# A change to a kernel

A Trainium2 kernel in raw Bass. Each change is traced through the code before it is run; then its result is given, and at the end why.

## The inputs

From the reference program:

~~~python
D_MODEL = 1024
BATCH = 1
SEQ = 512
DEPTH = 1
CHUNK = 64
N_META = 16
N_HEADS = 8
HEAD_DIM = 64
V_HEAD_DIM = 2 * HEAD_DIM
ATT_QK = N_HEADS * 2 * HEAD_DIM
ATT_V = N_HEADS * V_HEAD_DIM
CONV_CH = D_MODEL
CONV_K = 31
D_FF = 2816
FFN_CONV_K = 3
QB = 128
NEG_INF = -1e30
IN_COLS = 2 * ATT_QK + ATT_V + 2 * CONV_CH + 2 * D_MODEL
DEPTH_2 = 2
EXPAND = 2
D_MIX = EXPAND * D_MODEL
D_CONV = D_MIX // 2
D_RET = D_MIX - D_CONV
CONV_GROUPS = 8
CONV_K_2 = 3
RET_HEADS = 8
RET_HEAD_DIM = D_RET // RET_HEADS
CHUNK_2 = 128
ROPE_BASE = 10000.0
NORM_EPS = 1e-6
IN_COLS_2 = 4 * D_CONV + 4 * D_RET
_drawn_inputs = setup_inputs
def setup_inputs(seed=0):
    out = dict(first_inputs(seed))
    for name, value in second_inputs(seed + 1).items():
        if name != "x":
            out[name + "_2"] = value
    return out
def setup_inputs(seed=0):
    import zlib
    import numpy as np
    out = dict(_drawn_inputs(seed))
    spreads = {}
    factors = {'conv_ln_b': 3.718}
    for name, (base, spread) in spreads.items():
        noise = np.random.default_rng([zlib.crc32(name.encode()), seed]).standard_normal(out[name].shape)
        drawn = base * np.exp(spread * noise) if base else spread * noise
        out[name] = __import__('jax').numpy.asarray(drawn.astype(out[name].dtype))
    for name, factor in factors.items():
        out[name] = (out[name] * factor).astype(out[name].dtype)
    return out
~~~

## The kernel

This version passes the check below. Parts that the changes do not touch are left out, as marked.

~~~python
import concourse.bass as bass
from concourse import mybir
from contextlib import ExitStack
P = 128
D = 1024
KT = D // P
SEQ = 512
META = 16
T1 = META + SEQ
ROW = 576
LOW = 256
HIGH = T1 - LOW
CW = 256
NQT = SEQ // P
# ... lines 15 to 22 left out
LAYERS = 2
# ... lines 24 to 36 left out
C_DW, C_FW = 0, 256
C_FB = C_FW + 132
C_SUB = C_FB + 44
C_V = 512
V_CB, V_LW, V_LB, V_MIX, V_FFN, V_PRE, V_ADD = [C_V + 8 * n for n in range(6)] + [C_V + 56]
# ... lines 42 to 48 stand in the diff
G_TAPS = 10
A_TAPS = TAPS - G_TAPS
def build(nc, io, out):
    fp32, f32r, i32 = mybir.dt.float32, mybir.dt.float32r, mybir.dt.int32
    ALU, ACT, AX = mybir.AluOpType, mybir.ActivationFunctionType, mybir.AxisListType
# ... lines 54 to 62 left out
    with ctx:
# ... lines 64 to 72 left out
        ident = sb("ident", [P, P])
        ones = sb("ones", [P, 1])
        ssum = sb("ssum", [P, T1])
        sq = sb("sq", [P, 2, T1])
        nf = sb("nf", [P, 2, T1])
        rb = sb("rb", [P, 2, T1])
        var = sb("var", [P, 10])
        pw = sb("pw", [P, 10])
# ... lines 81 to 84 left out
        es = sb("es", [P, 2, 4])
# ... lines 86 to 88 left out
        pp2 = sb("pp2", [P, 8])
        head_ms = sb("head_ms", [P, 8])
# ... lines 91 to 93 left out
        with area:
# ... lines 95 to 100 left out
            with ExitStack() as a:
# ... lines 102 to 109 left out
                with ExitStack() as c:
                    z = sb("z", [P, 4, FPAD + T1], fp32, c)
                    zy = sb("zy", [P, 4, T1], fp32, c)
                    outs = sb("outs", [P, 2, D], fp32, c)
# ... lines 114 to 122 left out
        with ExitStack() as c:
            s_hi = sb("s_hi", [P, KT, SEQ], f32r, c)
            s_lo = sb("s_lo", [P, KT, SEQ], f32r, c)
# ... lines 126 to 131 left out
            with ExitStack() as r:
                rk = sb("rk", [P, 2, SEQ], fp32, r)
                rq = sb("rq", [P, 2, SEQ], fp32, r)
                rv = sb("rv", [P, NQT, CW], fp32, r)
                st = sb("st", [P, SEQ + 384 + 256 + 128], fp32, r)
# ... lines 137 to 139 left out
                cy = sb("cy", [P, 2, SEQ], fp32, r)
                cz = sb("cz", [P, 2, SEQ], fp32, r)
        with ExitStack() as c:
            ob = sb("ob", [P, KT, SEQ], fp32, c)
        at, atm = nf[:, 0, 0:NQT * P], nf[0:META, 1, 0:P]
# ... lines 145 to 150 stand in the diff
        raw_full = [sem(f"raw_full{j}") for j in range(2)]
        hi_full = [sem(f"hi_full{j}") for j in range(2)]
        lo_full = [sem(f"lo_full{j}") for j in range(2)]
        acc_full = [sem(f"acc_full{j}") for j in range(2)]
        evac = [sem(f"evac{j}") for j in range(2)]
        ld_x = [sem(f"ld_x{q}") for q in range(NQT + 1)]
        stored = [sem(f"stored{j}") for j in range(2)]
        s = {n: sem(n) for n in (
            "h_zero pp hv pwh rp2 cbr z_silu cz_silu o_sc obw ld_vec ld_freq xsq_full xsums ld_par "
            "ld_small const_done pads_done pt_full pt_done x_full x_done lam_p lam_s lam_e lam_d "
            "lam_full lam_done pos_f pos_full pos_done trig_s trig_done h_full sq_full ss_full st_sum "
            "st_var st_pow st_bc rb_full nf_full nh_full n_full conv mean_sum mean_all mean_bc "
            "mean_full xc_full t_full su_full uh_full ul_full s_full s_max e_full sm a_full at_psum "
# ... lines 164 to 170 stand in the diff
            def load(j, b, src, first=False, kt=KT):
                if not first:
                    sp.wait_ge(ld_x[0], 16)
                    sp.wait_ge(lo_full[j], b)
                sp.dma_start(raw[j][:, 0:kt, :], src).then_inc(raw_full[j], 16)
# ... lines 176 to 231 left out
        def _(pool):
            pool.memset(ident[:, :], 0.0).then_inc(s["const_done"], 1)
# ... lines 234 to 251 left out
            def power(r, cols):
                pool.wait_ge(s["st_var"], r + 1)
                pool.tensor_tensor(pw[:, 0:cols], var[:, 0:cols], minus_half[:, 0:cols],
                                   ALU.pow).then_inc(s["st_pow"], 1)
# ... lines 256 to 267 left out
            for half in range(2):
                for jj in range(2):
                    pool.wait_ge(evac[jj], 2 * B_LAY - 1 + 2 * half)
                pool.memset(h[:, half * 4:half * 4 + 4, META:], 0.0).then_inc(s["h_zero"], 1)
            with pool.Fori(0, LAYERS) as l:
                power(l * LAY_ST + ST_LAY, 4)
                power(l * LAY_ST + ST_LAY + 1, 4)
                pool.wait_ge(s["st_pow"], l * LAY_ST + ST_LAY + 2)
                for hh in range(2):
                    pool.tensor_tensor(pp2[:, 4 * hh:4 * hh + 4], pw[:, 0:4], pw[:, 0:4], ALU.mult).then_inc(s["pp"], 1)
                    pool.tensor_copy(pp[:, 4 * hh:4 * hh + 4], pw[:, 0:4]).then_inc(s["pp"], 1)
                with pool.Fori(0, 4) as i:
                    pool.wait_ge(s["st_var"], l * LAY_ST + i + ST_LAY + 3)
                    pool.tensor_tensor(pw[:, 0:8], var[:, 0:8], minus_half[:, 0:8], ALU.pow).then_inc(s["pwh"], 1)
                    pool.wait_ge(s["pwh"], l * 4 + i + 1)
                    pool.wait_ge(s["pp"], l * 4 + 4)
                    pool.tensor_tensor(pw[:, 0:8], pw[:, 0:8], pp[:, :], ALU.mult).then_inc(s["st_pow"], 1)
            power(ST_END, 4)
        @block.tensor
        def _(pe):
            def tile(j, jj, f, b, x_hi_, x_lo_, width, kt=KT, k0=0, start=True, stop=True,
                     ready=None, part=None):
                ks = range(kt) if part is None else part
                if ks[0] == 0:
                    if jj == 0:
                        pe.wait_ge(lo_full[j], b + 1)
                    if start:
                        pe.wait_ge(evac[jj], f + 1)
                pieces = [(0, 0, width, 0)] if width <= 512 else [(0, 0, LOW, 512 - LOW), (1, LOW, HIGH, 0)]
                for k in ks:
                    if ready is not None:
                        pe.wait_ge(s[ready[0]], ready[1] + k + 1)
                    passes = ((w_hi, x_lo_), (w_hi, x_hi_), (w_lo, x_hi_))
                    for p, (w, x) in enumerate(passes):
                        for bank, c, n, at_ in pieces:
                            last = pe.matmul(acc[jj][:, bank, at_:at_ + n], w[j][:, k, jj * P:(jj + 1) * P],
                                             x[:, k0 + k, c:c + n],
                                             start=start and k == 0 and p == 0,
                                             stop=stop and k == kt - 1 and p == 2)
                return last
# ... lines 308 to 311 left out
            def chunk(j, b, f, x_hi_, x_lo_, width, kt=KT, ready=None, steps=None):
                for jj, ks in steps(kt) if steps else ((0, range(kt)), (1, range(kt))):
                    last = tile(j, jj, f, b, x_hi_, x_lo_, width, kt, ready=None if jj else ready, part=ks)
                    if ks[-1] == kt - 1:
                        last.then_inc(acc_full[jj], 1)
            def token_sums(r, srcs, last_col):
                blocks = [q * P for q in range(NQT)] + ([last_col] if last_col else [])
                for n, src in enumerate(srcs):
                    for q, c in enumerate(blocks):
                        last = pe.matmul(sc[:, 0, n * len(blocks) + q:n * len(blocks) + q + 1],
                                         src[:, c:c + P], ones[:, 0:1], start=True, stop=True)
                last.then_inc(s["st_sum"], 1)
            def broadcast(r, dsts, meta):
                pe.wait_ge(s["st_pow"], r + 1)
                nb = NQT + meta
                for n, dst in enumerate(dsts):
                    for q in range(NQT):
                        last = pe.matmul(dst[:, 0, q * P:(q + 1) * P],
                                         pw[:, n * nb + q:n * nb + q + 1].to_broadcast([P, P]),
                                         ident[:, :], start=True, stop=True)
                    if meta:
                        last = pe.matmul(dst[:, 1, 0:META],
                                         pw[:, n * nb + NQT:n * nb + NQT + 1].to_broadcast([P, P]),
                                         ident[:, P - META:P], start=True, stop=True)
                last.then_inc(s["st_bc"], 1)
            for j in range(2):
                pe.sem_inc(evac[j], 1)
            pe.wait_ge(s["const_done"], 4)
            for q in range(NQT + 1):
                dst = (sc, tr)[q % 2]
# ... lines 342 to 370 left out
            with pe.Fori(0, 4) as i:
                b1 = i * 2 + B_ATT + 1
                f1 = i * 4 + 2 * B_ATT + 2
                def v_block(q):
# ... lines 375 to 377 left out
                    if q % NQT == 0:
                        pe.wait_ge(evac[jj], f1 + 1)
                    c = META + q * P if q < NQT else 0
                    dst = acc[0][:, q // 2, (q % 2) * CW:(q % 2 + 1) * CW] if q < NQT else acc[1][0:META, 0, 0:CW]
# ... lines 382 to 385 left out
                    if q >= NQT - 1:
                        last.then_inc(acc_full[jj], 1)
                done = [0]
                def fill(n):
                    for x in range(done[0], done[0] + n):
                        c, jj, k = x // (2 * KT), x // KT % 2, x % KT
                        last = tile((1, 0, 1)[c], jj, f1 + 1 + c, b1 + (c + 1) // 2, n_hi, n_lo, T1, part=[k])
                        if k == KT - 1:
                            last.then_inc(acc_full[jj], 1)
                    done[0] += n
                unit0 = i * UNITS
                def scores(uu):
                    hh, kind = uu // 5, KINDS[uu % 5]
                    if kind is None:
                        pe.wait_ge(s["const_done"], 4)
                    if uu == 0:
                        pe.wait_ge(evac[0], f1 + 1)
                        pe.wait_ge(evac[1], f1 + 1)
# ... lines 404 to 421 left out
                def turn(uu):
                    kind = KINDS[uu % 5]
                    a = e[:, uu % 2, 0]
                    m = META if kind is None else P
                    if kind is None:
                        pe.wait_ge(s["const_done"], 4)
                    pe.wait_ge(s["a_full"], unit0 + uu + 1)
                    if uu % 5 == 3:
                        pe.wait_ge(s["e_full"], unit0 + uu + 2)
                    if uu > 0:
                        pe.wait_ge(s["o_full"], unit0 + uu)
                    last = pe.transpose(tr[0:META, 1, P:P + m], a[0:m, 0:META], ident[0:m, 0:m])
                    for q in range(0 if kind is None else kind + 1):
                        last = pe.transpose(tr[:, 0, q * P:(q + 1) * P], a[:, META + q * P:META + (q + 1) * P],
                                            ident[:, :])
                    last.then_inc(s["at_psum"], 1)
                def weigh(uu):
                    hh, kind = uu // 5, KINDS[uu % 5]
                    m = META if kind is None else P
                    hc = slice(hh * P, (hh + 1) * P)
                    if uu == 0:
                        pe.wait_ge(evac[0], f1 + 2)
                        pe.wait_ge(evac[1], f1 + 2)
# ... lines 445 to 451 left out
                pe.wait_ge(s["rb_full"], i + ST_HEADS)
# ... lines 453 to 480 left out
            def g_conv(a, b):
                for x in range(a, b):
                    j, jj, k = x // (2 * KT), x // KT % 2, x % KT
                    last = tile(j, jj, 2 * B_CO - 2 + j, B_CO - 1, n_hi, n_lo, T1, part=[k])
                    if k == KT - 1:
                        last.then_inc(acc_full[jj], 1)
            pe.wait_ge(s["rb_full"], ST_HEADS + 4)
# ... lines 488 to 493 left out
            for q in range(NQT + 1):
                dst = tr[:, 0, q * P:(q + 1) * P] if q < NQT else tr[:, 1, 0:META]
                rhs = ident[:, :] if q < NQT else ident[:, P - META:P]
                last = pe.matmul(dst, var[:, q:q + 1].to_broadcast([P, P]), rhs, start=True, stop=True)
# ... lines 498 to 500 left out
            token_sums(ST_LN, [ssum], T1 - P)
            g_conv(17, 24)
            pe.wait_ge(s["mean_full"], 1)
            broadcast(ST_LN, [tr], 1)
            g_conv(24, 32)
            with pe.Fori(0, 2) as i:
                for j in range(2):
                    chunk(j, i + B_CO, i * 2 + 2 * B_CO + j, n_hi, n_lo, T1,
                          ready=("ul_full", 0) if j == 0 else None, steps=None if j else steps_in_turn)
            with pe.Fori(0, 2) as i:
                for j in range(2):
                    chunk(j, i + B_WO, i * 2 + 2 * B_WO + j, m_hi, m_lo, T1,
                          ready=("m_done", 0) if j == 0 else None, steps=None if j else steps_last_late)
            pe.wait_ge(s["ss_full"], 2 * KT)
            token_sums(ST_FFN, [ssum], T1 - P)
            broadcast(ST_FFN, [tr], 1)
            def feed_forward(b0, f0, g0, n, kt):
                with pe.Fori(0, n) as i:
                    for j in range(2):
                        chunk(j, i + b0, i * 2 + f0 + j, n_hi, n_lo, T1, ready=("n_full", KT) if j == 0 else None,
                              steps=None if j else steps_in_turn)
                with pe.Fori(0, 2) as i:
                    for j in range(2):
                        chunk(j, i + (b0 + n), i * 2 + (f0 + 2 * n) + j, m_hi, m_lo, SEQ, kt,
# ... lines 525 to 528 left out
            pe.matmul(sc[:, 0, 0:SEQ], ones[0:1, 0:1].to_broadcast([1, P]), sin[0:1, :], start=True,
                      stop=True).then_inc(s["pos_full"], 1)
            feed_forward(B_FF + 2 * FF_B, 2 * (B_FF + 2 * FF_B), 2 * KT, 3, FT - 2 * KT)
            pe.wait_ge(s["pos_done"], 1)
            with pe.Fori(0, LAYERS) as l:
# ... lines 534 to 539 stand in the diff
                tile(0, 0, f_l, b_l, s_hi, s_lo, SEQ, ready=("n_full", l * KT + 2 * KT)).then_inc(acc_full[0], 1)
                tile(0, 1, f_l, b_l, s_hi, s_lo, SEQ, part=range(0, 6))
                pe.wait_ge(s["ss_full"], l * (2 * KT) + 4 * KT)
                token_sums(None, [ssum], 0)
                tile(0, 1, f_l, b_l, s_hi, s_lo, SEQ, part=range(6, KT)).then_inc(acc_full[1], 1)
                tile(1, 0, f_l + 1, b_l, s_hi, s_lo, SEQ).then_inc(acc_full[0], 1)
                broadcast(st_l + 1, [tr], 0)
                tile(1, 1, f_l + 1, b_l, s_hi, s_lo, SEQ).then_inc(acc_full[1], 1)
                with pe.Fori(0, 4) as i:
                    b1, f1 = b_l + i * 2, f_l + i * 4
                    hd0 = l * 8 + i * 2
                    pe.wait_ge(lo_full[0], b1 + 2)
                    for q in range(NQT):
                        jj = q // 2
                        if q % 2 == 0:
                            pe.wait_ge(evac[jj], f1 + 3)
                        for k in range(KT):
                            for p, (x, w) in enumerate(((s_lo, w_hi), (s_hi, w_hi), (s_hi, w_lo))):
# ... lines 558 to 560 left out
                        if q % 2:
                            last.then_inc(acc_full[jj], 1)
                    def z_steps(a, b):
                        for x in range(a, b):
                            last = tile(1, x // KT, f1 + 3, b1 + 1, s_hi, s_lo, SEQ, part=[x % KT])
                            if x % KT == KT - 1:
                                last.then_inc(acc_full[x // KT], 1)
# ... lines 568 to 574 stand in the diff
                            w = SEQ - kb * P
                            dst = scores_at(kb)
                            last = pe.matmul(dst, rk[:, hh, kb * P:(kb + 1) * P], rq[:, hh, kb * P:SEQ],
# ... lines 578 to 609 stand in the diff
                        chunk(n % 2, b1 + n // 2, f1 + n, s_hi, s_lo, SEQ)
                for n in range(2):
                    chunk(n, b_l + 15, f_l + 30 + n, s_hi, s_lo, SEQ)
                with pe.Fori(0, 4) as i:
                    b1, f1 = b_l + i + 16, f_l + i + 32
# ... lines 615 to 617 left out
                    last.then_inc(s["wo_half"], 1)
                    for jj in range(2):
                        tile(1, jj, f1, b1, x_hi, x_lo, SEQ, k0=8, start=False,
                             ready=("ret_done", l * 8) if jj == 0 else None).then_inc(acc_full[jj], 1)
            pe.wait_ge(s["ss_full"], (2 * LAYERS + 3) * KT)
            token_sums(None, [ssum], 0)
            pe.wait_ge(s["obw"], KT)
            pe.wait_ge(s["st_var"], ST_END + 1)
            for q in range(NQT):
                if q >= 2:
                    pe.wait_ge(s["o_cp"], q - 1)
                for dst, src, c in ((tr if q % 2 else acc[0], ob, 0), (sc if q % 2 else acc[1], h, META)):
                    for t in range(KT):
                        last = pe.transpose(dst[:, t // 4, (t % 4) * P:(t % 4 + 1) * P],
                                            src[:, t, c + q * P:c + (q + 1) * P], ident[:, :])
# ... lines 633 to 638 left out
        def _(act):
            def hi(j, b, wait):
# ... lines 641 to 643 left out
                act.activation(w_hi[j][:, :, :], raw[j][:, :, :], ACT.Copy).then_inc(hi_full[j], 1)
            def hi_for(j, b, f):
                hi(j, b, (acc_full[1], f - 1))
            def copy_tile(jj, f, dst, func=ACT.Copy, scale=1.0, src=None):
                act.wait_ge(acc_full[jj], f + 1)
                act.activation(dst, pair(acc[jj]) if src is None else src, func, scale=scale).then_inc(evac[jj], 1)
            def square(n, t, src, wait, j=None, width=T1, first=False):
# ... lines 651 to 653 left out
                act.activation(sq[:, t % 2 if j is None else j, 0:width], src, ACT.Square).then_inc(s["sq_full"], 1)
            def rstd(r, srcs, meta):
                act.wait_ge(s["st_bc"], r + 1)
                for n, src in enumerate(srcs):
                    last = act.activation(rb[:, n, 0:SEQ], src[:, 0, :], ACT.Copy)
                    if meta:
                        last = act.activation(rb[:, n, SEQ:T1], src[:, 1, 0:META], ACT.Copy)
                last.then_inc(s["rb_full"], 1)
            def round_n(idx, width):
                for t in range(KT):
                    act.wait_ge(s["nf_full"], idx + (t + 1))
                    act.activation(n_hi[:, t, 0:width], nf[:, t % 2, 0:width], ACT.Copy).then_inc(s["nh_full"], 1)
            for n, name in enumerate(("lambda_q1", "lambda_k1", "lambda_q2", "lambda_k2")):
                act.dma_start(lam4[:, n * HD:(n + 1) * HD], io[name]).then_inc(s["ld_small"], 16)
            for q in range(NQT + 1):
# ... lines 669 to 672 left out
                act.activation((sq, nf)[q % 2].rearrange("p a n -> p (a n)")[:, 0:KT * n].rearrange("p (t n) -> p t n", n=n),
                               h[:, :, c:c + n], ACT.Square).then_inc(s["xsq_full"], 1)
            hi(0, 0, None)
            act.wait_ge(s["st_bc"], 1)
            act.activation(rb[:, 0, META:T1], tr[:, 0, :], ACT.Copy)
            act.activation(rb[:, 0, 0:META], tr[:, 1, 0:META], ACT.Copy).then_inc(s["rb_full"], 1)
# ... lines 679 to 682 left out
            act.activation(w_hi[1][:, :, :], raw[1][:, :, :], ACT.Copy).then_inc(hi_full[1], 1)
# ... lines 684 to 696 left out
            def heads(i, last):
# ... lines 698 to 715 left out
                def copy_at(uu):
# ... lines 717 to 722 left out
                    act.activation(atm[:, 0:m], tr[0:META, 1, P:P + m], ACT.Copy).then_inc(s["at_full"], 1)
                def copy_o(uu):
                    hh, kind = uu // 5, KINDS[uu % 5]
                    c, m = (0, META) if kind is None else (META + kind * P, P)
                    act.wait_ge(s["o_psum"], unit0 + uu + 1)
                    act.activation(one(oT[:, ds(i * 2 + hh, 1), c:c + m]), tr[:, 1, 0:m],
                                   ACT.Copy).then_inc(s["o_full"], 1)
# ... lines 730 to 759 left out
                for hh in range(2):
                    act.activation(sq[:, hh, :], one(oT[:, ds(i * 2 + hh, 1), :]), ACT.Square).then_inc(s["head_sq"], 1)
# ... lines 762 to 774 left out
            act.activation(rb[:, 1, SEQ:T1], tr[:, 1, 0:META], ACT.Copy).then_inc(s["mean_full"], 1)
# ... lines 776 to 781 left out
            for t in range(KT):
# ... lines 783 to 788 left out
                act.activation(n_hi[:, t, 0:T1], sq[:, t % 2, :], ACT.Copy).then_inc(s["uh_full"], 1)
            with act.Fori(0, 2) as i:
                for j in range(2):
                    f = i * 2 + 2 * B_CO + j
                    hi_for(1 - j, i + B_CO + j, f + 1)
                    for jj in range(2):
                        t = i * 4 + 2 * j + jj
                        act.wait_ge(s["m_full"], t + 1)
                        act.activation(one(m_hi[:, ds(t, 1), 0:T1]), nf[:, jj, :], ACT.Copy).then_inc(s["mh_full"], 1)
            def squares_of_h(i, b, f, n, nxt=True, src=h, width=T1):
                for j in range(2):
                    if j == 0 or nxt:
                        hi_for(1 - j, b + j, f + j + 1)
                    for jj in range(2):
                        t = i * 4 + 2 * j + jj
                        act.wait_ge(evac[jj], f + j + 2)
                        act.wait_ge(s["ss_full"], t + (n - 1))
                        act.activation(sq[:, jj, 0:width], one(src[:, ds(t, 1), :]), ACT.Square).then_inc(s["sq_full"], 1)
            with act.Fori(0, 2) as i:
                squares_of_h(i, i + B_WO, i * 2 + 2 * B_WO, KT)
            rstd(ST_FFN, [tr], 1)
            act.dma_start(cos[0:1, :].bitcast(i32), io["positions_2"]).then_inc(s["ld_pos"], 16)
            round_n(KT, T1)
            def up(b0, f0, g0, n):
                with act.Fori(0, n) as i:
                    f, tl = i * 2 + f0, i * 2 + g0
                    for j in range(2):
# ... lines 816 to 818 left out
                        for jj in range(2):
                            c = tl + (jj + j * FT)
                            act.wait_ge(evac[jj], f + j + 2)
# ... lines 822 to 828 left out
                    for jj in range(2):
                        act.wait_ge(s["g_full"], tl + jj + 1)
                        act.activation(one(m_hi[:, ds(i * 2 + jj, 1), 0:SEQ]), nf[:, jj, 0:SEQ], ACT.Copy).then_inc(s["gh_full"], 1)
# ... lines 832 to 840 left out
                squares_of_h(i, B_LAY - 2 + i, 2 * (B_LAY - 2 + i), 2 * KT, nxt=i == 0, src=ob, width=SEQ)
            act.wait_ge(s["trig_s"], 1)
            act.activation(cos[:, :], cos[:, :], ACT.Sin).then_inc(s["trig_done"], 1)
            act.activation(sin[:, :], sin[:, :], ACT.Sin, scale=freq[:, 1:2]).then_inc(s["trig_done"], 1)
# ... lines 845 to 861 stand in the diff
                    hd0 = l * 8 + i * 2
                    act.dma_start(decay[:, :, :], io["decay"][ds(i * 2, 2)].rearrange("h p n -> p h n")).then_inc(s["ld_decay"], 16)
                    hi_for(0, b1 + 1, f1 + 2)
                    hi_for(1, b1 + 1, f1 + 3)
# ... lines 866 to 882 stand in the diff
                        act.activation(one(x_hi[:, ds(i * 2 + 8 + hh, 1), :]), nf[:, hh, 0:SEQ],
                                       ACT.Copy).then_inc(s["reth_full"], 1)
                with act.Fori(0, 4) as i:
                    b1, f1 = b_l + i * 2 + 8, f_l + i * 4 + 16
                    tc = l * 8 + i * 2
                    hi_for(0, b1 + 1, f1 + 2)
                    for jj in range(2):
                        act.wait_ge(evac[jj], f1 + 3)
                        act.activation(cy[:, jj, :], cp[:, jj, FPAD:], ACT.Copy,
# ... lines 892 to 894 left out
                    for jj in range(2):
                        act.wait_ge(evac[jj], f1 + 5)
                        act.activation(cz[:, jj, :], cz[:, jj, :], ACT.Silu).then_inc(s["cz_silu"], 1)
                    hi_for(1, b1 + 2, f1 + 5)
                    for jj in range(2):
                        act.wait_ge(s["cm_full"], tc + jj + 1)
                        act.activation(one(x_hi[:, ds(i * 2 + jj, 1), :]), nf[:, jj, 0:SEQ],
                                       ACT.Copy).then_inc(s["ch_full"], 1)
                def project(i, nxt=True):
                    b1, f1 = b_l + i + 16, f_l + i + 32
                    if nxt:
                        hi(0, b1 + 1, (s["wo_half"], l * 4 + i + 1))
                    for jj in range(2):
                        act.wait_ge(acc_full[jj], f1 + 1)
                        act.wait_ge(s["ss_full"], l * (2 * KT) + i * 2 + (4 * KT + jj - 1))
                        act.activation(one(ob[:, ds(i * 2 + jj, 1), :]), acc[jj][:, 0, :], ACT.Copy)
                        act.activation(sq[:, jj, 0:SEQ], acc[jj][:, 0, :], ACT.Square).then_inc(evac[jj], 1)
                    if nxt:
                        hi(1, b1 + 1, (acc_full[1], f1 + 1))
# ... lines 914 to 916 left out
            act.wait_ge(s["st_pow"], ST_END + 1)
            for q in range(NQT):
# ... lines 919 to 921 left out
                act.activation(outs[:, q % 2, :].rearrange("p (a n) -> p a n", a=2), (tr if q % 2 else acc[0])[:, :, :],
                               ACT.Copy, scale=pw[:, q:q + 1]).then_inc(s["o_sc"], 1)
        @block.vector
        def _(dve):
            def lo(j, b):
                dve.wait_ge(hi_full[j], b + 1)
                dve.tensor_tensor(w_lo[j][:, :, :], raw[j][:, :, :], w_hi[j][:, :, :].bitcast(fp32),
                                  ALU.subtract).then_inc(lo_full[j], 1)
# ... lines 930 to 939 left out
            def mean_square(r, cols, scale, eps):
                dve.wait_ge(s["st_sum"], r + 1)
                dve.tensor_scalar(var[:, 0:cols], sc[:, 0, 0:cols], scale, eps, ALU.mult,
                                  ALU.add).then_inc(s["st_var"], 1)
            def normalise(r, idx, weight, c0, width):
                dve.wait_ge(s["rb_full"], r + 1)
# ... lines 946 to 982 left out
            dve.tensor_scalar(sub_w[:, :], par[:, C_SUB:C_SUB + 1], 0.5 * (1.0 - LAMBDA_INIT), None, ALU.mult).then_inc(s["prep"], 1)
# ... lines 984 to 986 left out
            def tap(t, k, before, first=False):
                src = one(u[:, ds(t, 1), k:k + T1])
                dst = one(y[:, ds(t, 1), :])
# ... lines 990 to 992 left out
                if first:
                    dve.tensor_scalar(dst, src, w, par[:, ds(t + V_CB, 1)], ALU.mult, ALU.add).then_inc(s["conv"], 1)
# ... lines 995 to 1012 left out
            dve.wait_ge(s["prep"], 1)
            def glu(i, taps):
                f = i * 2 + 2 * B_GLU
                lo(1, i + B_GLU)
                if taps:
                    for jj in range(2):
                        dve.wait_ge(evac[jj], f + 1)
# ... lines 1020 to 1023 left out
                for jj in range(2):
                    dve.wait_ge(acc_full[jj], f + 2)
                    dve.tensor_tensor(one(u[:, ds(i * 2 + jj, 1), PAD:]), pair(acc[jj]), sq[:, jj, :],
                                      ALU.mult).then_inc(evac[jj], 1)
# ... lines 1028 to 1031 left out
            for jj in range(2):
                dve.wait_ge(evac[jj], 2 * B_ATT + 1)
# ... lines 1034 to 1037 left out
            dve.tensor_copy(neg_lam[:, :], sc[:, 1, 0:1]).then_inc(s["lam_done"], 1)
            dve.wait_ge(s["lam_done"], 1)
            with dve.Fori(0, 4) as i:
# ... lines 1041 to 1100 left out
                dve.wait_ge(s["rb_full"], i + ST_HEADS + 1)
# ... lines 1102 to 1105 left out
                for hh in range(2):
                    o_t = one(oT[:, ds(i * 2 + hh, 1), :])
                    dve.wait_ge(evac[hh], f1 + 3)
                    dve.wait_ge(s["head_y"], i * 2 + hh + 1)
# ... lines 1110 to 1113 left out
            dve.tensor_scalar(var[:, 0:5], sc[:, 0, 0:5], 1.0 / D, None, ALU.mult).then_inc(s["mean_v"], 1)
# ... lines 1115 to 1117 left out
            for t in range(KT):
                dve.tensor_tensor(y[:, t, :], y[:, t, :], rb[:, 1, :], ALU.subtract).then_inc(s["xc_full"], 1)
# ... lines 1120 to 1124 left out
            dve.wait_ge(s["rb_full"], ST_LN + 1)
# ... lines 1126 to 1129 left out
            for t in range(KT):
                if t >= 2:
                    dve.wait_ge(s["su_full"], t - 1)
                dve.tensor_tensor(nf[:, t % 2, :], y[:, t, :], rb[:, 0, :], ALU.mult).then_inc(s["t_full"], 1)
# ... lines 1134 to 1138 left out
            with dve.Fori(0, 2) as i:
                for j in range(2):
                    f = i * 2 + 2 * B_CO + j
                    lo(1 - j, i + B_CO + j)
                    for jj in range(2):
                        t = i * 4 + 2 * j + jj
                        dve.wait_ge(acc_full[jj], f + 1)
                        dve.scalar_tensor_tensor(out=nf[:, jj, :], in0=one(ga[:, ds(t, 1), :]), scalar=1.0,
                                                 in1=pair(acc[jj]), op0=ALU.add, op1=ALU.mult).then_inc(evac[jj], 1)
                        dve.wait_ge(evac[jj], f + 2)
# ... lines 1149 to 1155 left out
            def add_to_h(i, b, f, n=None, nxt=True, c0=0):
                for j in range(2):
                    if j == 0 or nxt:
                        lo(1 - j, b + j)
                    for jj in range(2):
                        h_t = one(h[:, ds(i * 4 + 2 * j + jj, 1), c0:])
                        dve.wait_ge(acc_full[jj], f + j + 1)
                        dve.tensor_tensor(h_t, acc[jj][:, 0, :] if c0 else pair(acc[jj]), h_t, ALU.add).then_inc(evac[jj], 1)
# ... lines 1164 to 1174 left out
            def up(b0, g0, n):
                with dve.Fori(0, n) as i:
# ... lines 1177 to 1189 left out
                    for jj in range(2):
                        dve.wait_ge(s["ffs_full"], tl + jj + 1)
                        dve.wait_ge(s["ff"], tl * 4 + 7 + jj)
                        dve.tensor_tensor(nf[:, jj, 0:SEQ], zy[:, jj, META:], zy[:, 2 + jj, META:], ALU.mult).then_inc(s["g_full"], 1)
# ... lines 1194 to 1209 left out
            trig = [0]
            def t_step(ins):
                trig[0] += 1
                ins.then_inc(s["trig"], 1)
                dve.wait_ge(s["trig"], trig[0])
            dve.wait_ge(s["ld_freq"], 16)
            dve.tensor_scalar(ang, sc[:, 0, :], freq[:, 0:1], None, ALU.mult).then_inc(s["pos_done"], 1)
            dve.wait_ge(s["pos_done"], 1)
            for dst, turn in ((sin, 0.0), (cos, 0.25)):
                t_step(dve.tensor_scalar(kk, ang, 1.0 / TWO_PI, turn, ALU.mult, ALU.add))
                t_step(dve.tensor_scalar(kk, kk, ROUND, ROUND, ALU.add, ALU.subtract))
                t_step(dve.scalar_tensor_tensor(out=dst[:, :], in0=kk, scalar=-PI_1, in1=ang, op0=ALU.mult, op1=ALU.add))
                for part in (PI_2, PI_3):
                    t_step(dve.scalar_tensor_tensor(out=dst[:, :], in0=kk, scalar=-part, in1=dst[:, :], op0=ALU.mult,
                                                    op1=ALU.add))
                t_step(dve.tensor_scalar(dst[:, :], dst[:, :], turn * TWO_PI, PI_MAX, ALU.add, ALU.min))
                last = dve.tensor_scalar(dst[:, :], dst[:, :], -PI_MAX, None, ALU.max)
                if dst is sin:
# ... lines 1228 to 1230 left out
            for i in range(2):
                for j in range(2):
                    b, f = B_LAY - 2 + i, 2 * (B_LAY - 2 + i)
                    if i == 0 or j == 0:
                        lo(1 - j, b + j)
                    for jj in range(2):
                        t = i * 4 + 2 * j + jj
                        dve.wait_ge(acc_full[jj], f + j + 1)
                        dve.tensor_tensor(ob[:, t, :], acc[jj][:, 0, :], h[:, t, META:], ALU.add).then_inc(evac[jj], 1)
                    for jj in range(2):
                        t = i * 4 + 2 * j + jj
                        add_square(2 * KT, t, (s["sq_full"], t + 2 * KT + 1), jj, width=SEQ)
            dve.wait_ge(s["trig_done"], 2)
            with dve.Fori(0, LAYERS) as l:
                b_l = l * LAY_B + B_LAY
# ... lines 1246 to 1256 stand in the diff
                            dve.wait_ge(s["h_full"], l * KT + (t - 1))
                        dve.scalar_tensor_tensor(out=nf[:, t % 2, 0:SEQ], in0=ob[:, t, :],
                                                 scalar=par[:, ds(l * 8 + (V_ADD + t), 1)], in1=rb[:, 0, 0:SEQ],
                                                 op0=ALU.mult, op1=ALU.mult).then_inc(s["post"], 1)
                    if 1 <= t <= KT:
                        dve.wait_ge(s["post"], l * KT + t)
                        dve.tensor_tensor(h[:, t - 1, META:], h[:, t - 1, META:], nf[:, (t - 1) % 2, 0:SEQ],
                                          ALU.add).then_inc(s["h_full"], 1)
                    if t >= 2:
                        dve.wait_ge(s["nh_full"], l * KT + (2 * KT + t - 1))
                        dve.scalar_tensor_tensor(out=s_lo[:, t - 2, :], in0=h[:, t - 2, META:],
                                                 scalar=par[:, ds(l * 8 + (V_PRE + t - 2), 1)],
                                                 in1=s_hi[:, t - 2, :].bitcast(fp32), op0=ALU.mult,
                                                 op1=ALU.subtract).then_inc(s["n_full"], 1)
                for t in range(KT):
                    dve.wait_ge(s["sq_full"], l * KT + (3 * KT + t + 1))
# ... lines 1273 to 1279 stand in the diff
                    hd0 = l * 8 + i * 2
                    def rotate(jj, f, dst, before):
                        x, t2 = acc[jj], nf[:, jj, 0:SEQ]
                        if before is not None:
                            dve.wait_ge(s["qk_full"], before)
                        dve.wait_ge(acc_full[jj], f + 1)
                        dve.tensor_tensor(t2[HD:P], x[0:HD, 0, :], sin[0:HD, :], ALU.mult)
                        dve.tensor_tensor(t2[0:HD], x[HD:P, 0, :], sin[HD:P, :], ALU.mult)
                        dve.tensor_tensor(dst[:, jj, :], x[:, 0, :], cos[:, :], ALU.mult).then_inc(evac[jj], 1)
                        dve.wait_ge(evac[jj], f + 2)
                        dve.tensor_tensor(dst[:, jj, :], dst[:, jj, :], t2, ALU.add).then_inc(s["qk_full"], 1)
                    def decays(hh):
                        dve.wait_ge(s["st_psum"], hd0 + hh + 1)
                        if hh == 0:
                            dve.wait_ge(s["ld_decay"], l * 64 + i * 16 + 16)
                        else:
                            dve.wait_ge(s["ro_psum"], hd0 + 1)
                        c = 0
                        for kb in range(NQT):
                            w = SEQ - kb * P
                            src = scores_at(kb)
                            last = dve.scalar_tensor_tensor(out=st[:, c:c + w], in0=src, scalar=pp2[:, kb:kb + 1],
                                                            in1=decay[:, hh, 0:w], op0=ALU.mult, op1=ALU.mult)
                            c += w
                        last.then_inc(s["st_full"], 1)
                    for jj in range(2):
                        rotate(jj, f1, rq, None)
                    lo(0, b1 + 1)
                    for jj in range(2):
                        rotate(jj, f1 + 1, rk, l * 16 + i * 4 + jj + 1)
                    lo(1, b1 + 1)
                    def scale_z(jj):
                        dve.wait_ge(acc_full[jj], f1 + 4)
                        dve.tensor_tensor(rk[:, jj, :], acc[jj][:, 0, :], rp[:, :], ALU.mult).then_inc(evac[jj], 1)
                    dve.wait_ge(s["pp"], l * 4 + 4)
# ... lines 1315 to 1335 stand in the diff
                        dve.tensor_tensor(one(x_lo[:, x_t, :]), nf[:, jj, 0:SEQ], one(x_hi[:, x_t, :]).bitcast(fp32),
                                          ALU.subtract).then_inc(s["ret_done"], 1)
                    dve.wait_ge(s["ret_done"], hd0 + 2)
                start_sum(0)
                dve.memset(cp[:, :, 0:FPAD], 0.0).then_inc(s["cpad"], 1)
                dve.tensor_tensor(rb[:, 0, 0:SEQ], rp[:, :], rp[:, :], ALU.mult).then_inc(s["rp2"], 1)
                with dve.Fori(0, 4) as i:
# ... lines 1343 to 1345 left out
                    for jj in range(2):
                        dve.wait_ge(acc_full[jj], f1 + 1)
                        dve.tensor_tensor(cc[:, jj, :], acc[jj][:, 0, :], rb[:, 0, 0:SEQ], ALU.mult).then_inc(evac[jj], 1)
                    lo(0, b1 + 1)
                    for jj in range(2):
                        dve.wait_ge(evac[jj], f1 + 2)
                        dve.wait_ge(acc_full[jj], f1 + 2)
                        dve.tensor_tensor(cp[:, jj, FPAD:], acc[jj][:, 0, :], cc[:, jj, :], ALU.mult).then_inc(evac[jj], 1)
# ... lines 1354 to 1362 left out
                    lo(1, b1 + 1)
                    for jj in range(2):
                        dve.wait_ge(acc_full[jj], f1 + 3)
                        dve.wait_ge(s["cconv"], tc * 2 + 3 + jj)
                        dve.tensor_tensor(cy[:, jj, :], acc[jj][:, 0, :], cy[:, jj, :], ALU.mult).then_inc(evac[jj], 1)
                    for jj in range(2):
                        dve.wait_ge(evac[jj], f1 + 4)
                        dve.tensor_tensor(cy[:, jj, :], cy[:, jj, :], rp[:, :], ALU.mult).then_inc(s["cbr"], 1)
                    lo(0, b1 + 2)
                    for jj in range(2):
                        dve.wait_ge(acc_full[jj], f1 + 4)
                        dve.tensor_tensor(cz[:, jj, :], acc[jj][:, 0, :], rp[:, :], ALU.mult).then_inc(evac[jj], 1)
                    for jj in range(2):
                        dve.wait_ge(s["cz_silu"], tc + jj + 1)
                        dve.tensor_tensor(nf[:, jj, 0:SEQ], cy[:, jj, :], cz[:, jj, :], ALU.mult).then_inc(s["cm_full"], 1)
                    lo(1, b1 + 2)
                    for jj in range(2):
                        x_t = ds(i * 2 + jj, 1)
                        dve.wait_ge(s["ch_full"], tc + jj + 1)
                        dve.tensor_tensor(one(x_lo[:, x_t, :]), nf[:, jj, 0:SEQ], one(x_hi[:, x_t, :]).bitcast(fp32),
                                          ALU.subtract).then_inc(s["c_done"], 1)
                    dve.wait_ge(s["c_done"], tc + 2)
                def project(i, nxt=True):
                    b1, f1 = b_l + i + 16, f_l + i + 32
                    if nxt:
                        lo(0, b1 + 1)
                    for jj in range(2):
                        dve.wait_ge(evac[jj], f1 + 2)
                        dve.wait_ge(s["ss_full"], ss_l + i * 2 + (KT + jj))
                        dve.wait_ge(s["ss_zero"], l * 2 + 5)
                        dve.tensor_tensor(ssum[:, 0:SEQ], ssum[:, 0:SEQ], sq[:, jj, 0:SEQ], ALU.add).then_inc(s["ss_full"], 1)
                    if nxt:
                        lo(1, b1 + 1)
                with dve.Fori(0, 3) as i:
                    project(i)
                project(3, nxt=False)
            def weigh(a, b):
                for t in range(a, b):
# ... lines 1401 to 1407 stand in the diff
                rows_q = outs[:, q % 2, :].rearrange("p (a n) -> p a n", a=2)
                dve.tensor_tensor(rows_q, rows_q, (sc if q % 2 else acc[1])[:, :, :], ALU.add).then_inc(s["o_cp"], 1)
NAMES = ["x", "meta_tokens", "norm_mix_w", "w_in", "lambda_q1", "lambda_k1", "lambda_q2", "lambda_k2", "subln_w",
         "conv_dw_w", "conv_dw_b", "conv_ln_w", "conv_ln_b", "w_conv_out", "w_out", "norm_ffn_w", "w_up", "ffn_dw_w",
# ... lines 1412 to 1422 left out
def kernel(**inputs):
# ... lines 1424 to 1433 left out
    out = nc.dram_tensor("out_0", (1, SEQ, D), mybir.dt.float32, kind="ExternalOutput").ap()
# ... lines 1435 to 1437 left out
~~~

## The check

Each version is built for the chip and then run in the instruction-level simulator with its race detector on. The run must end, and the outputs must be finite and agree with the reference within bounds. A version can fail by a data race, a semaphore race, a deadlock, NaN or inf, wrong values, a read of memory that it has not written, or a refusal by the build. The simulator fills memory that was never written with NaN and refuses most reads of bytes that still belong to an earlier tile.

## Change 1, to the kernel above

~~~diff
--- before.py
+++ after.py
@@ -42,7 +42,9 @@
 C_C2 = C_V + 80
 ST_MIX, ST_HEADS, ST_LN, ST_FFN, ST_LAY = 0, 1, 5, 6, 7
 LAY_ST = 6
+LAY_BC = 2
 ST_END = ST_LAY + LAYERS * LAY_ST
+BC_END = ST_LAY + LAYERS * LAY_BC
 KINDS = [None, 0, 1, 2, 3]
 UNITS = 10
 SM_STEPS = 2 * (2 + 3 * 3 + 7)
@@ -145,6 +147,10 @@
         acc = [ctx.enter_context(nc.psum_tensor(f"acc{j}", [P, 2, 512], fp32)) for j in range(2)]
         sc = ctx.enter_context(nc.psum_tensor("sc", [P, 2, 512], fp32))
         tr = ctx.enter_context(nc.psum_tensor("tr", [P, 2, 512], fp32))
+        def st_at(kb):
+            return kb * SEQ - P * (kb * (kb - 1) // 2)
+        def ret_at(hh):
+            return tr[:, 1 - hh, :]
         def scores_at(kb):
             w = SEQ - kb * P
             return sc[:, kb, 0:w] if kb < 2 else tr[:, 0, (kb - 2) * 256:(kb - 2) * 256 + w]
@@ -164,7 +170,7 @@
             "at_full o_psum o_full head_sq head_y ya_full m_full mh_full m_done zy0_full ff ffs_full "
             "g_full gh_full gl_full qk_full st_psum st_full ro_psum ro_full ret ret_full reth_full "
             "ret_done cy0_full cconv cm_full ch_full c_done post ld_pos o_tr o_cp ss_zero mean_v "
-            "wo_half retm ld_decay trig cpad prep").split()}
+            "wo_half retm ld_decay trig cpad prep turned").split()}
         block = ctx.enter_context(nc.Block())
         @block.sync
         def _(sp):
@@ -534,6 +540,7 @@
                 b_l = l * LAY_B + B_LAY
                 f_l = l * LAY_F + 2 * B_LAY
                 st_l = l * LAY_ST + ST_LAY
+                bc_l = l * LAY_BC + ST_LAY
                 pe.wait_ge(s["ss_full"], l * (2 * KT) + 3 * KT)
                 token_sums(None, [ssum], 0)
                 broadcast(st_l, [tr], 0)
@@ -568,7 +575,7 @@
                     def scores_t(hh):
                         if hh == 0:
                             pe.wait_ge(s["qk_full"], l * 16 + i * 4 + 4)
-                            pe.wait_ge(s["rb_full"], st_l + i + 2)
+                            pe.wait_ge(s["rb_full"], bc_l + 2)
                         else:
                             pe.wait_ge(s["st_full"], hd0 + 1)
                         for kb in range(NQT):
@@ -578,32 +585,33 @@
                                              start=True, stop=True)
                         last.then_inc(s["st_psum"], 1)
                     def retain(hh):
+                        dst = ret_at(hh)
                         pe.wait_ge(s["st_full"], hd0 + hh + 1)
                         if hh == 0:
                             pe.wait_ge(evac[0], f1 + 4)
                             pe.wait_ge(evac[1], f1 + 4)
-                        else:
-                            pe.wait_ge(s["ro_full"], hd0 + 1)
-                        c = 0
-                        for kb in range(NQT):
-                            w = SEQ - kb * P
-                            last = pe.matmul(tr[:, 1, kb * P:SEQ], rv[:, kb, hh * P:(hh + 1) * P],
-                                             st[:, c:c + w], start=kb == 0, stop=kb == NQT - 1)
-                            c += w
+                        for q in range(NQT):
+                            for kb in range(q + 1):
+                                c = st_at(kb) + (q - kb) * P
+                                last = pe.matmul(dst[:, q * P:(q + 1) * P], st[:, c:c + P],
+                                                 rv[:, kb, hh * P:(hh + 1) * P], start=kb == 0, stop=kb == q)
                         last.then_inc(s["ro_psum"], 1)
+                    def turn(hh):
+                        pe.wait_ge(s["retm"], hd0 + hh + 1)
+                        for q in range(NQT):
+                            last = pe.transpose(sc[:, hh, q * P:(q + 1) * P], rq[:, hh, q * P:(q + 1) * P], ident[:, :])
+                        last.then_inc(s["turned"], 1)
                     scores_t(0)
                     z_steps(0, 4)
                     scores_t(1)
                     retain(0)
                     z_steps(4, 8)
                     retain(1)
-                    z_steps(8, 11)
-                    pe.wait_ge(s["ret"], l * 8 + i * 2 + 2)
-                    token_sums(None, [sq[:, 0], sq[:, 1]], 0)
-                    z_steps(11, 16)
-                    broadcast(st_l + i + 2, [tr, sc], 0)
-                    for n in range(2):
-                        chunk(n, b1 + 2, f1 + 4 + n, s_hi, s_lo, SEQ)
+                    z_steps(8, 16)
+                    for jj in range(2):
+                        tile(0, jj, f1 + 4, b1 + 2, s_hi, s_lo, SEQ).then_inc(acc_full[jj], 1)
+                        turn(jj)
+                    chunk(1, b1 + 2, f1 + 5, s_hi, s_lo, SEQ)
                 with pe.Fori(0, 3) as i:
                     b1, f1 = b_l + i * 2 + 9, f_l + i * 4 + 18
                     for n in range(4):
@@ -845,17 +853,17 @@
             with act.Fori(0, LAYERS) as l:
                 b_l = l * LAY_B + B_LAY
                 f_l = l * LAY_F + 2 * B_LAY
-                st_l = l * LAY_ST + ST_LAY
+                bc_l = l * LAY_BC + ST_LAY
                 hi(0, b_l, (acc_full[1], f_l))
                 hi(1, b_l, (acc_full[1], f_l))
-                rstd(st_l, [tr], 0)
+                rstd(bc_l, [tr], 0)
                 for t in range(KT):
                     act.wait_ge(s["h_full"], l * KT + (t + 1))
                     act.activation(s_hi[:, t, :], h[:, t, META:], ACT.Copy,
                                    scale=par[:, ds(l * 8 + (V_PRE + t), 1)]).then_inc(s["nh_full"], 1)
                 for t in range(KT):
                     square(l * (2 * KT) + 3 * KT, t, h[:, t, META:], (s["h_full"], l * KT + (t + 1)), width=SEQ)
-                act.wait_ge(s["st_bc"], st_l + 2)
+                act.wait_ge(s["st_bc"], bc_l + 2)
                 act.activation(rp[:, :], tr[:, 0, :], ACT.Copy).then_inc(s["rb_full"], 1)
                 with act.Fori(0, 4) as i:
                     b1, f1 = b_l + i * 2, f_l + i * 4
@@ -866,17 +874,18 @@
                     for jj in range(2):
                         copy_tile(jj, f1 + 2, rv[:, 2 * jj:2 * jj + 2, :].rearrange("p q n -> p (q n)"),
                                   src=acc[jj][:, 0, :])
-                    def copy_ret(hh):
+                    def square_sums(hh):
                         act.wait_ge(s["ro_psum"], hd0 + hh + 1)
-                        act.activation(sq[:, hh, 0:SEQ], tr[:, 1, :], ACT.Square).then_inc(s["ret"], 1)
-                        act.activation(rq[:, hh, :], tr[:, 1, :], ACT.Copy).then_inc(s["ro_full"], 1)
+                        for q in range(NQT):
+                            last = act.activation(sq[:, hh, q * P:(q + 1) * P], ret_at(hh)[:, q * P:(q + 1) * P],
+                                                  ACT.Square, accum_out=es[:, hh, q:q + 1])
+                        last.then_inc(s["ret"], 1)
                     hi_for(0, b1 + 2, f1 + 4)
-                    copy_ret(0)
-                    copy_ret(1)
+                    square_sums(0)
+                    square_sums(1)
                     for jj in range(2):
                         act.wait_ge(evac[jj], f1 + 5)
                         act.activation(rk[:, jj, :], rk[:, jj, :], ACT.Silu).then_inc(s["z_silu"], 1)
-                    rstd(st_l + i + 2, [tr, sc], 0)
                     hi_for(1, b1 + 2, f1 + 5)
                     for hh in range(2):
                         act.wait_ge(s["ret_full"], hd0 + hh + 1)
@@ -1246,11 +1255,12 @@
                 f_l = l * LAY_F + 2 * B_LAY
                 st_l = l * LAY_ST + ST_LAY
                 ss_l = l * (2 * KT) + 3 * KT
-                mean_square(st_l, 4, 1.0 / D, 1e-6)
+                bc_l = l * LAY_BC + ST_LAY
+                mean_square(bc_l, 4, 1.0 / D, 1e-6)
                 start_sum(0)
                 lo(0, b_l)
                 dve.wait_ge(s["h_zero"], 2)
-                dve.wait_ge(s["rb_full"], st_l + 1)
+                dve.wait_ge(s["rb_full"], bc_l + 1)
                 for t in range(KT + 2):
                     if t < KT:
                         if t >= 2:
@@ -1273,7 +1283,7 @@
                     dve.wait_ge(s["ss_zero"], l * 2 + 4)
                     dve.wait_ge(s["ss_full"], ss_l + t)
                     dve.tensor_tensor(ssum[:, 0:SEQ], ssum[:, 0:SEQ], sq[:, t % 2, 0:SEQ], ALU.add).then_inc(s["ss_full"], 1)
-                mean_square(st_l + 1, 4, 1.0 / D, 1e-6)
+                mean_square(bc_l + 1, 4, 1.0 / D, 1e-6)
                 lo(1, b_l)
                 with dve.Fori(0, 4) as i:
                     b1, f1 = b_l + i * 2, f_l + i * 4
@@ -1315,21 +1325,25 @@
                     decays(0)
                     decays(1)
                     lo(0, b1 + 2)
-                    dve.wait_ge(s["rb_full"], st_l + 2)
+                    dve.wait_ge(s["rb_full"], bc_l + 2)
                     scale_z(0)
-                    dve.wait_ge(s["st_sum"], st_l + i + 3)
-                    dve.tensor_tensor(head_ms[:, :], sc[:, 0, 0:8], pp2[:, :], ALU.mult).then_inc(s["hv"], 1)
+                    dve.wait_ge(s["ret"], hd0 + 2)
+                    dve.tensor_tensor(head_ms[:, :], es[:, :, :].rearrange("p a n -> p (a n)"), pp2[:, :],
+                                      ALU.mult).then_inc(s["hv"], 1)
                     dve.wait_ge(s["hv"], l * 4 + i + 1)
                     dve.tensor_scalar(var[:, 0:8], head_ms[:, :], 1.0 / P, 1e-6, ALU.mult, ALU.add).then_inc(s["st_var"], 1)
                     scale_z(1)
-                    dve.wait_ge(s["rb_full"], st_l + i + 3)
-                    for jj in range(2):
-                        dve.tensor_tensor(nf[:, jj, 0:SEQ], rq[:, jj, :], rb[:, jj, 0:SEQ], ALU.mult).then_inc(s["retm"], 1)
+                    dve.wait_ge(s["st_pow"], st_l + i + 3)
+                    for hh in range(2):
+                        dve.tensor_tensor(rq[:, hh, :].rearrange("p (q n) -> p q n", n=P),
+                                          ret_at(hh).rearrange("p (q n) -> p q n", n=P),
+                                          pw[:, 4 * hh:4 * hh + 4].rearrange("p (q o) -> p q o", o=1).to_broadcast([P, NQT, P]),
+                                          ALU.mult).then_inc(s["retm"], 1)
+                    lo(1, b1 + 2)
                     for jj in range(2):
                         dve.wait_ge(s["z_silu"], hd0 + jj + 1)
-                        dve.wait_ge(s["retm"], hd0 + jj + 1)
-                        dve.tensor_tensor(nf[:, jj, 0:SEQ], nf[:, jj, 0:SEQ], rk[:, jj, :], ALU.mult).then_inc(s["ret_full"], 1)
-                    lo(1, b1 + 2)
+                        dve.wait_ge(s["turned"], hd0 + jj + 1)
+                        dve.tensor_tensor(nf[:, jj, 0:SEQ], sc[:, jj, :], rk[:, jj, :], ALU.mult).then_inc(s["ret_full"], 1)
                     for jj in range(2):
                         x_t = ds(i * 2 + 8 + jj, 1)
                         dve.wait_ge(s["reth_full"], hd0 + jj + 1)
@@ -1401,7 +1415,7 @@
                     dve.tensor_scalar(ob[:, t, :], ob[:, t, :], par[:, V_ADD + 16 + t:V_ADD + 17 + t], None,
                                       ALU.mult).then_inc(s["obw"], 1)
             weigh(0, 3)
-            mean_square(ST_END, 4, 1.0 / D, 1e-6)
+            mean_square(BC_END, 4, 1.0 / D, 1e-6)
             weigh(3, KT)
             for q in range(NQT):
                 dve.wait_ge(s["o_sc"], q + 1)
~~~

### Trace

1. Hunks in order.
 - Constants: `LAY_BC = 2` and `BC_END = 7 + 2*2 = 11`. `ST_END` stays 7 + 12 = 19.
 - Helpers: `st_at(kb)` gives offsets into `st`. `ret_at(hh)` is `tr` bank 1 for head 0 and bank 0 for head 1.
 - Semaphore `turned` is added.
 - PE layer head: `bc_l`. `scores_t` waits `rb_full` at `bc_l + 2`.
 - PE retention: `retain` puts tokens on partitions, `turn` transposes `rq` into `sc` bank `hh`, and the per-head `token_sums` and `broadcast` go.
 - ACT: `rstd` and the `st_bc` wait use `bc_l`. `copy_ret` becomes `square_sums` into `es`, and the per-head `rstd` goes.
 - DVE: `mean_square` and `rb_full` counts use `bc_l`. `head_ms` reads `es`, `rq` is written from `ret_at * pw`, `nf` from `sc * rk`, and `lo(1, b1 + 2)` moves up.
 - Tail: `mean_square(BC_END, ...)`.

2. Counters. Do the split numbers agree with the increments? Per layer, `st_sum`, `st_bc` and `rb_full` each rise by 2 (two `token_sums`, two `broadcast`, one `rstd` plus the `rp` copy).
 - Layer 0 has bc_l = 7, so the waits are 8 and 9. Layer 1 has bc_l = 9, with waits 10 and 11. The tail waits `st_sum` at 12, which is 7 + 4 + 1.
 - `st_var` and `st_pow` still rise by 6 per layer: two `mean_square`/`power` pairs plus four head trips. For l = 1, i = 3, st_l = 13 and the DVE wait is 13 + 3 + 3 = 19; Pool's increments by then are 7 + 12 = 19.
 - The tail `pe.wait_ge(s["st_var"], ST_END + 1)` is 20 and is met by the final `mean_square`. PE `broadcast(st_l)` waits on `st_pow`, so its 6-step base is right. All agree.

3. Retention arithmetic. `st_at` gives 0, 512, 1024-128 = 896, 1536-384 = 1152, matching the widths 512, 384, 256, 128 that `decays` writes. For q = 2, kb = 1, c = 512 + 128 = 640, the second 128 queries of block 1, meaning token block 2. With q = 3, kb = 3, c = 1152 and the end is 1280 = 512+384+256+128, the size of `st`.
 The stationary operand is `st[key, token]` and the moving one `rv[key, value]`, so the output is [token, value]. Both are fp32 in SBUF with 128 partitions.

4. Four groups share one bank. Does a later `start` damage an earlier sum? Group q runs all its kb before q + 1 begins. The Trainium skill's PSUM page says a first matmul clears only written bits, not data, and nothing adds to finished columns again. The sums survive.

5. Bank ownership inside a trip. `scores_at` uses `sc` 0, `sc` 1 and `tr` 0.
 - `retain(0)` writes `tr` 1, which the scores never use.
 - `retain(1)` writes `tr` 0 after `st_full` reaches hd0 + 2, so `decays(1)` has read the scores there.
 - The removed `ro_full` wait guarded a shared bank; now ACT reads `tr` 1 while PE writes `tr` 0.
 - Before `retain`, `tr` 0 held the `rp` broadcast. `scores_t(0)` waits `rb_full >= bc_l + 2`, raised by that copy.
 - `turn(0)` writes `sc` 0 after `retm >= hd0 + 1`, which lies behind `decays(1)` on DVE. DVE reads `sc` bank jj only after `turned >= hd0 + jj + 1`; meanwhile PE writes the other bank.

6. Bank ownership across trips. Could the next `scores_t(0)` overwrite `sc` while DVE still reads it? It waits `qk_full` at l*16 + i*4 + 4, raised by rotations behind `dve.wait_ge(s["ret_done"], hd0 + 2)`; that count needs `reth_full`, hence `ret_full`, hence the `sc` reads. The next `retain(0)` overwrites `tr` 1 only after PE has waited `retm` for both heads, and `retm` follows `ret >= hd0 + 2`, so ACT's squares have read too.

7. `es`, `sq` and removed waits. `es` is [P, 2, 4] and flattens to hh*4 + q, the order of `pp2` and `pw`. It holds sums of squares over 128 values, and DVE scales by 1.0/P. Its increment sits on the fourth ACT operation, and ACT is a strict FIFO. The next trip rewrites `es` after `ro_psum`, behind `turn`, behind `retm`, behind the `head_ms` read.
 `accum_out` is fp32 [P, 1] on an ACT read of PSUM; the ScalarE page allows PSUM operands and an accumulator output. Whether it restarts per instruction is not printed; the attention lines that fill `es` are left out.
 `sq` no longer has a PE reader in this loop. Its earlier DVE readers finish before `ss_full` reaches the count PE needs.

8. Scaling. Pool forms `var^-0.5 * pp`, with `pp` the token rstd and `pp2` its square. `head_ms = es * pp2` is the true sum of squares, as queries were not scaled. The result is a per-token factor, and tokens are now partitions, so `pw[:, 4*hh + q]` multiplies block q rightly. `turn` brings it to [value, token], matching `rk` for z.

9. `pw`, `var` and `rq` lifetimes.
 - Pool writes raw powers into `pw` first, but DVE waits `st_pow`, raised by the second write.
 - Pool's next overwrite waits `st_var` from the following trip, issued after DVE waited `turned`, which depends on both `retm` operations. For trip 0, PE's `broadcast(st_l + 1)` read `pw` before `ro_psum`, on which `ret` and then `st_var` depend.
 - `rq` is overwritten after `scores_t(1)` read it, since `decays(1)` waited `st_psum >= hd0 + 2`. The next rotation into `rq` follows `turned >= hd0 + 2`.

10. Operand legality of the `retm` multiply: one PSUM tensor, one SBUF tensor with a zero inner step, fp32 SBUF output, all [128, 4, 128]. The `nf` multiply also has one PSUM input. Transposes are 128 by 128 fp32 with a matching identity.

11. Deadlock check.
 - PE `tile(0, 0, f1+4, ...)` needs `lo_full[0]` and evac at f1 + 5, given by `lo(0, b1 + 2)` and `scale_z(0)`. `turn(0)` needs `retm`, behind `scale_z(1)`, whose `acc_full[1]` at f1 + 4 comes from the finished `z_steps(8, 16)`.
 - `lo(1, b1 + 2)` needs ACT's `hi_for(1, ...)`, behind square sums and SiLU; SiLU needs evac f1 + 5, already issued on DVE. ACT waits on `ret_full` only after that rounding.
 - `chunk(1, ...)` needs evac f1 + 6 from the next trip's rotations, for which DVE must pass `turned >= hd0 + 2`; `turn(1)` precedes that chunk. No cycle is found.

12. `rb` after the loop. The per-head copies are gone; `rb[:, 0]` is next written by DVE as `rp * rp`, after DVE's own reads. Layer 1's `rstd` follows the `ss_full` chain ending layer 0. Nothing printed reads the removed rows or waits on `ro_full`.

13. Weighing: no fault follows from the printed lines. The riskiest new access is `turn` writing `sc` and its next reuse by the scores, closed by `dve.wait_ge(s["turned"], hd0 + jj + 1)` and the `ret_done` wait ahead of the rotations. Residual doubt lies in left-out lines and accumulator handling. The forecast is a pass.

Verdict before the run: it passes the check (chance of passing: 85 in 100).

### Result

The version passed the check. It also gave the right result on a Trainium2 chip.

## Why change 1 passed

A near version failed with a data race:

~~~text
RaceCondition: Single-core race (core 0)
READ(rv) without proper synchronization with prior op WRITE(rv) which is Activation instruction #592, but this READ is only synchronized with Activation instructions through #591.
Prior Instruction I-5510 : ACT Activation wait:S[acc_full1]>=R[Activation_tmp_5505] out=[dt.float32@rv_set+512:[[1024, 128], [1, 512]]] in=[dt.float32@acc1_set:[[1024, 128], [1, 512]], 0, 1, 0] func=ActivationFunctionType.Copy  update:S[evac1]++1
[cut]
~~~

From that version to this one:

~~~diff
--- before.py
+++ after.py
@@ -588,4 +588,7 @@
                         dst = ret_at(hh)
                         pe.wait_ge(s["st_full"], hd0 + hh + 1)
+                        if hh == 0:
+                            pe.wait_ge(evac[0], f1 + 4)
+                            pe.wait_ge(evac[1], f1 + 4)
                         for q in range(NQT):
                             for kb in range(q + 1):
~~~

It holds because `retain` reads `rv` only after ACT has filled it. ACT writes `rv` in `copy_tile(jj, f1 + 2, rv[:, 2 * jj:2 * jj + 2, :]...)`, and each copy raises `evac[jj]`. The counters start at 1, so the copy of tile f1 + 2 brings `evac[jj]` to f1 + 4. That is what `pe.wait_ge(evac[0], f1 + 4)` and `pe.wait_ge(evac[1], f1 + 4)` demand under `hh == 0`. The change rewrote the loop that reads `rv[:, kb, ...]` below these waits and kept them.

The near version lacks both waits. Its message names the write at `rv_set+512` from `acc1`, with `evac1`: the copy for `jj = 1`, ACT #592. The read was ordered only through #591.

In the printed code `evac[0]` was covered anyway: `z_steps(0, 4)` starts with `tile(1, 0, f1 + 3, ...)`, which waits `evac[0] >= f1 + 4`. The same wait on `evac[1]` comes only with x = 8, in `z_steps(8, 16)`, after both `retain` calls. The `st_full` wait orders DVE's `st`, and ACT's roundings that DVE waits on before that stand ahead of the copies. The wait on `evac[1]` is therefore the one that closes the reported pair. The rule comes from the message: a cross-engine read needs a wait covering its write.

The trace in hindsight. The step that decided it was 13, resting on the counter, bank and lifetime checks of steps 2 to 12. They cover the real new hazards, but none traced `rv`: step 3 uses it as the moving operand without asking who writes it. The near version's fault therefore lay outside the trace, and this version does not have it.

Step 11 says `chunk(1, ...)` "needs evac f1 + 6 from the next trip's rotations". For i = 3 there is no next trip: the conv branch's `cc` multiply raises `evac` to f1 + 6. DVE still passes `turned` first, so no cycle follows.

Step 7 left the restart of `accum_out` open. The passing simulator run and the right chip result settle that doubt for this use, each for itself.

To carry over. When a PE loop that reads an ACT-filled buffer is rewritten, check each half's `evac` wait by count: a later tile's wait may already cover one accumulator and come too late for the other.
